# A change to a kernel

A Trainium2 kernel in raw Bass. Each change is traced through the code before it is run; then its result is given, and at the end why.

## The inputs

From the reference program:

~~~python
D_MODEL = 2048
BATCH = 1
SEQ = 512
DEPTH = 2
DEC_BATCH = 8
DEC_SEQ = 1
PAST_LEN = 2048
PAGE_SIZE = 128
HEAD_DIM = 128
H_A = D_MODEL // (2 * HEAD_DIM)
G_A = 2
R_A = H_A // G_A
CMP_BLOCK = 32
CMP_HID = 256
SEL_BLOCK = 64
N_SEL = 16
WINDOW = 512
H_B = D_MODEL // (2 * HEAD_DIM)
G_B = 2
R_B = H_B // G_B
H_IDX = 16
D_IDX = 128
TOPK_MAX = 256
D_CONV = D_MODEL
CONV_W = 3
N_BUCKETS = 32
REL_MAX_DIST = 1024
Q_BLOCK = 128
RMS_EPS = 1e-6
NEG = -1e30
SEL_FORCE = 1e4
N_ATT = (DEPTH + 1) // 2
N_CONV = DEPTH // 2
ATT_SPLIT = (H_A * HEAD_DIM,) + (G_A * HEAD_DIM,) * 6 + (3 * H_A, H_A * HEAD_DIM, H_B * HEAD_DIM, G_B * HEAD_DIM, G_B * HEAD_DIM, H_IDX * D_IDX, H_IDX, D_IDX, H_B * HEAD_DIM)
P_ATT = sum(ATT_SPLIT)
D_ATT_OUT = (H_A + H_B) * HEAD_DIM
kernel_name = 'hybrid_nsa_dsa_shortconv_decoder_step'
~~~

The reference program's inputs, by name, type and shape:

~~~text
x_prompt: float32 [1, 512, 2048]
x_sample: float32 [8, 1, 2048]
cache_nsa_cmp_k: float32 [1, 160, 128, 2, 128]
cache_nsa_cmp_v: float32 [1, 160, 128, 2, 128]
cache_nsa_slc_k: float32 [1, 160, 128, 2, 128]
cache_nsa_slc_v: float32 [1, 160, 128, 2, 128]
state_nsa_win_k: float32 [1, 8, 512, 2, 128]
state_nsa_win_v: float32 [1, 8, 512, 2, 128]
cache_dsa_k: float32 [1, 160, 128, 2, 128]
cache_dsa_v: float32 [1, 160, 128, 2, 128]
cache_dsa_idx_k: float32 [1, 160, 128, 128]
state_conv: float32 [1, 8, 2, 2048]
page_table: int32 [8, 16]
c_prompt: float32 [1, 2048]
c_sample: float32 [8, 2048]
w_ada: float32 [2, 2048, 6144]
b_ada: float32 [2, 6144]
norm_g: float32 [2, 2048]
rel_bias: float32 [32, 16]
w_in_att: float32 [1, 2048, 8360]
w_out_att: float32 [1, 2048, 2048]
cmp_pe_k: float32 [1, 32, 128]
cmp_w1_k: float32 [1, 4096, 256]
cmp_w2_k: float32 [1, 256, 128]
cmp_pe_v: float32 [1, 32, 128]
cmp_w1_v: float32 [1, 4096, 256]
cmp_w2_v: float32 [1, 256, 128]
w_in_conv: float32 [1, 2048, 8192]
conv_w: float32 [1, 3, 2048]
conv_b: float32 [1, 2048]
w_out_conv: float32 [1, 2048, 2048]
final_norm_g: float32 [2048]
~~~

## The kernel

This version passes the check below. Parts that the changes do not touch are left out, as marked.

~~~python
from contextlib import ExitStack, contextmanager
import concourse.bass as bass
from concourse import mybir
F32 = mybir.dt.float32
F32R = mybir.dt.float32r
I32 = mybir.dt.int32
ALU = mybir.AluOpType
ACT = mybir.ActivationFunctionType
AX = mybir.AxisListType.X
P = 128
D = 2048
KT = D // P
T = 512
TT = T // P
NS = 8
# ... lines 16 to 18 left out
G = 2
NH = 8
NI = 16
PAST = 2048
PG = 16
# ... lines 24 to 35 left out
QA, KC, VC, KS, VS, KW, VW, ZA, QB, KB, VB, QI, KI, ZB, GW = 0, 8, 10, 12, 14, 16, 18, 20, 28, 36, 38, 40, 56, 57, 65
# ... lines 37 to 51 left out
class Kernel:
# ... lines 53 to 55 left out
        self.psum = ctx.enter_context(nc.psum_tensor("psum", [P, 8, 512], F32))
    def sb(self, name, shape, dt=F32, ctx=None):
        return (ctx or self.ctx).enter_context(self.nc.sbuf_tensor(name, shape, dt))
    def sem(self, name):
        handle = self.nc.alloc_semaphore(name=f"{name}_{self.stages}")
        if self.stages:
            self.stage_sems.append(handle)
# ... lines 63 to 81 left out
        return self.nc.dram_tensor(name, shape, F32, kind="Internal").ap()
class Split:
    def __init__(self, k, entry=None, turns=1):
# ... lines 85 to 87 left out
        self.high, self.used = k.sem("sp_high"), k.sem("sp_used")
    def hi(self, act, s, j=0):
        k, n = self.k, self.entry(s)
        act.wait_ge(k.w_in[n % 4], j * (16 * self.turns) + 16 * (n // 4 + 1))
        act.wait_ge(self.used, j * 4 + (s + 1))
# ... lines 93 to 97 left out
    def matmuls(self, pe, s, j, banks, ready=None):
# ... lines 99 to 101 left out
        for kt in range(KT):
# ... lines 103 to 107 left out
        mm.then_inc(self.used, 1)
    def part(self, pe, s, banks, kts, ready):
# ... lines 110 to 113 left out
        for kt in kts:
# ... lines 115 to 118 left out
        if kts[-1] == KT - 1:
            mm.then_inc(self.used, 1)
    def pair(self, pe, s, banks, ready):
        k = self.k
        for step in range(KT + 4):
            for i, kt in ((0, step), (1, step - 4)):
# ... lines 125 to 136 left out
                if kt == KT - 1:
                    mm.then_inc(self.used, 1)
# ... lines 139 to 143 left out
class Ada:
    def __init__(self, k, ctx, bank, tag):
        self.k, self.bank = k, bank
        self.rows_kept, self.turned, self.kept = (k.sem(f"ada_{n}") for n in ("rows_kept", "turned", "kept"))
# ... lines 148 to 151 left out
    def slot(self, pe, n, q, c, j=0, turns=0):
        k = self.k
        if q == 0:
            pe.wait_ge(self.rows_kept, j + (c + 1))
        pe.wait_ge(k.w_in[n % 4], j * (16 * turns) + 16 * (n // 4 + 1))
        for a in range(4):
            mm = pe.matmul(k.psum[32 * a:32 * a + 32, self.bank, :], k.c32[:, q * 4 + a, :], k.w[:, n % 4, a * 512:(a + 1) * 512], start=(q == 0), stop=(q == 3))
        mm.then_inc(k.w_free[n % 4], 1)
    def keep_rows(self, act, n, c, j=0, turns=0):
        act.wait_ge(self.k.w_free[n % 4], j * turns + (n // 4 + 1))
        act.wait_ge(self.turned, j + (c + 1))
        act.activation(self.rows[:, :], self.k.psum[:, self.bank, :], ACT.Copy).then_inc(self.rows_kept, 1)
    def turn(self, pe, c, j=0):
        k = self.k
        pe.wait_ge(self.rows_kept, j + (c + 2))
        pe.wait_ge(self.kept, j + (c + 1))
# ... lines 168 to 170 left out
    def add_bias(self, dve, at, c, j=0):
        k = self.k
        dve.wait_ge(self.turned, j + (c + 2))
        dve.tensor_tensor(k.adaT[:, at, :], k.psum[:, self.bank + 1, 0:4 * C9].rearrange("p (f c) -> p f c", c=C9), k.vT[:, at].unsqueeze(2).broadcast_to([P, 4, C9]), ALU.add).then_inc(self.kept, 1)
class Norm:
    def __init__(self, k, layer, ctx, hp=None, buffers=None):
        self.k, self.layer, self.hp = k, layer, hp
        self.at, self.steps = 48 * layer, 0
# ... lines 179 to 203 left out
    def then(self, ins):
# ... lines 205 to 207 left out
    def stats(self, dve, count=KT + 2, bank=0):
        k, step, then = self.k, self.step, self.then
# ... lines 210 to 215 left out
        dve.wait_ge(step, then(dve.reciprocal(t[:, :], rs[:, :])))
        dve.wait_ge(step, then(dve.tensor_tensor(rs[:, :], t[:, :], t[:, :], ALU.mult)))
        dve.wait_ge(step, then(dve.tensor_tensor(rs[:, :], rs[:, :], v[:, :], ALU.mult)))
        dve.wait_ge(step, then(dve.tensor_scalar(rs[:, :], rs[:, :], -0.5, 1.5, ALU.mult, ALU.add)))
        dve.wait_ge(step, then(dve.tensor_tensor(rs[:, :], rs[:, :], t[:, :], ALU.mult)))
# ... lines 221 to 225 left out
    def sample_rows(self, dve, kts):
        k, step, then, n = self.k, self.step, self.then, kts.stop - kts.start
        hs = self.hs[:, kts, :]
        dve.wait_ge(step, then(dve.tensor_tensor(hs, k.xT[:, kts, T:TC], self.rs[:, T:TC].unsqueeze(1).broadcast_to([P, n, NS]), ALU.mult)))
        dve.wait_ge(step, then(dve.tensor_tensor(hs, hs, self.ab[:, kts, 1:C9], ALU.mult)))
        dve.tensor_tensor(hs, hs, k.adaT[:, self.at + kts.start:self.at + kts.stop, 1:C9], ALU.add).then_inc(self.scaled, 1)
    def group(self, dve, g):
        k, hp, hs = self.k, self.hp, self.hs
        kts = slice(4 * g, 4 * g + 4)
        dve.wait_ge(self.step, self.then(self.scales(dve, kts)))
# ... lines 236 to 255 left out
def stage_front(k):
    nc, ps = k.nc, k.psum
# ... lines 258 to 261 left out
    with ExitStack() as ctx:
# ... lines 263 to 271 left out
        with nc.Block() as block:
            @block.sync
            def _(sp):
                def slot(n):
                    m, q = divmod(n, 4)
                    load_weights(k, sp, front_entry(n), k.i["w_ada"][0, q * 512:(q + 1) * 512, m % 2 * D + m // 2 * 512:m % 2 * D + m // 2 * 512 + 512])
# ... lines 278 to 302 left out
            def _(pe):
                ada.start(pe)
                pe.sem_inc(norm.sum_mm, 2)
                pe.sem_inc(sp_.used, 2)
# ... lines 307 to 312 left out
                pe.transpose(ps[:, 7, 96:208], vecs[:, :], k.ident[0:112, 0:112]).then_inc(vec_turned, 1)
# ... lines 314 to 385 left out
            def _(dve):
# ... lines 387 to 400 left out
                for g in range(4):
                    for m in {1: (4,), 2: (5,), 3: (6, 7)}.get(g, ()):
                        add(m)
                    dve.wait_ge(ada.kept, 2 * g + 3)
# ... lines 405 to 408 left out
def stage_project(k):
    nc, ps = k.nc, k.psum
# ... lines 411 to 430 left out
    with ExitStack() as ctx:
# ... lines 432 to 436 left out
        with nc.Block() as block:
            @block.sync
            def _(sp):
                w = k.i["w_in_att"]
                def body(j, seg):
                    first, _, col, layer, acol = seg
# ... lines 443 to 458 left out
            def _(pe):
# ... lines 460 to 466 left out
                def body(j, seg):
                    first = seg[0]
                    for s in range(4):
# ... lines 470 to 472 left out
                        if s % 2:
                            for q in (s - 1, s):
                                ada.slot(pe, ada_entry(4 * first + q), q, first, j, 2)
# ... lines 476 to 485 left out
            def _(act):
                def step(t, j, first=False, last=False):
                    if not last and t >= 2:
                        sp_.hi(act, t + 1, j)
                    act.wait_ge(sp_.used, j * 4 + (t + 3))
# ... lines 491 to 527 left out
            def _(dve):
                def step(t, j, first=False, last=False):
                    if not last and t >= 2:
                        sp_.lo(dve, t + 1, j)
                    dve.wait_ge(sp_.used, j * 4 + (t + 3))
# ... lines 533 to 584 left out
def stage_rows_and_index(k):
    nc, ps = k.nc, k.psum
# ... lines 587 to 589 left out
    table_in, turned, kept = (k.sem(f"rw_{n}") for n in ("table_in", "turned", "kept"))
# ... lines 591 to 593 left out
    mm_done, relu_done, added, cut = (k.sem(f"ip_{n}") for n in ("mm", "relu", "added", "cut"))
# ... lines 595 to 598 left out
    with ExitStack() as ctx:
# ... lines 600 to 611 left out
        with nc.Block() as block:
            @block.sync
            def _(sp):
# ... lines 615 to 630 left out
                for n in range(SRC, NT):
                    sp.wait_ge(turned, n - SRC + 1)
                    load_tile(n)
                    for h in heads_after.get(n - 1, []):
# ... lines 635 to 643 left out
            def _(pe):
# ... lines 645 to 653 left out
                for n, (tile, name) in enumerate(tiles):
                    pe.wait_ge(tile_in[n % SRC], 16 * (n // SRC + 1))
                    if n:
                        pe.wait_ge(kept, 2 * n)
                    for g in range(parts(name)):
                        for i in range(TT):
                            at = i * 256 + g * P
                            pe.transpose(ps[:, at // 512, at % 512:at % 512 + P], src[:, n % SRC, g, i * P:(i + 1) * P], k.ident)
                        mm = pe.transpose(ps[0:NS, 2, g * P:(g + 1) * P], src[:, n % SRC, g, T:TC], k.ident)
# ... lines 663 to 665 left out
                    for h in heads_after.get(n, []):
# ... lines 667 to 670 left out
            def _(act):
# ... lines 672 to 676 left out
                act.wait_ge(kept, 2)
                nc.scalar.activation(k.gw[:, :, 0:NGA], k.gw[:, :, 0:NGA], ACT.Exp, scale=-1.0).then_inc(k.s_sig, 1)
                nc.scalar.activation(k.gws[:, 0:NGA], k.gws[:, 0:NGA], ACT.Exp, scale=-1.0).then_inc(k.s_sig, 1)
                for n, (tile, name) in enumerate(tiles):
                    if name:
                        width = P * parts(name)
                        act.wait_ge(kept, 2 * (n + 1))
# ... lines 684 to 687 left out
                        if name[:3] == "win":
                            out_s = out_s[:, :, WIN - 1:WIN]
                        act.dma_start(out_s.rearrange(flat_s), rows_s[:, n % 2, 0:width]).then_inc(rows_out[n % 2], 16)
                    for h in heads_after.get(n, []):
# ... lines 692 to 703 left out
            def _(dve):
                def add(h):
                    dve.wait_ge(relu_done, PIECES * (h + 1))
                    dve.wait_ge(added, h + 2)
                    for i in range(TT):
                        ins = dve.scalar_tensor_tensor(out=sc[:, off(i):off(i + 1)], in0=rl[:, h % 2, off(i):off(i + 1)], scalar=k.gw[:, i, NGA + h:NGA + h + 1],
                                                       in1=sc[:, off(i):off(i + 1)], op0=ALU.mult, op1=ALU.add)
                    ins.then_inc(added, 1)
                def queries():
                    dve.wait_ge(got, 16)
                    dve.wait_ge(zero, 2)
                    for pad, tile in ((k.qpa, QA), (k.qpb, QB)):
                        for s in range(NS):
                            at = s * 64 + s % 4 * NH
                            own = pad[:, at:at + 72].rearrange("p (g h) -> p g h", g=G)[:, :, 0:4]
                            dve.tensor_scalar(own, k.sT[:, tile:tile + NH, s].rearrange("p (g h) -> p g h", g=G), SCALE, None, ALU.mult).then_inc(step, 1)
# ... lines 720 to 722 left out
                for n, (tile, name) in enumerate(tiles):
# ... lines 724 to 726 left out
                    if not name:
                        dve.tensor_copy(k.gw[:, :, 0:NGA], whole[:, :, 0:NGA])
                        dve.tensor_copy(k.gw[:, :, NGA:NGW], whole[:, :, WI_ROW:WI_ROW + NI]).then_inc(kept, 1)
                        dve.tensor_copy(k.gws[:, 0:NGA], ps[0:NS, 2, 0:NGA])
                        dve.tensor_copy(k.gws[:, NGA:NGW], ps[0:NS, 2, WI_ROW:WI_ROW + NI]).then_inc(kept, 1)
# ... lines 732 to 734 left out
                    dve.tensor_copy(rows[:, n % 2, :, 0:width], whole[:, :, 0:width]).then_inc(kept, 1)
                    dve.tensor_copy(rows_s[:, n % 2, 0:width], ps[0:NS, 2, 0:width]).then_inc(kept, 1)
# ... lines 737 to 746 left out
                    for h in heads_after.get(n - 1, []):
# ... lines 748 to 777 left out
def stage_index_sample(k):
    nc, ps = k.nc, k.psum
    arrived = [k.sem("is_arrived0"), k.sem("is_arrived1")]
    turned, kept, used, qcopy, relu_done, summed, scored, step = (k.sem(f"is_{n}") for n in
        ("turned", "kept", "used", "qcopy", "relu", "summed", "scored", "step"))
    with ExitStack() as ctx:
        pg = k.sb("is_pages", [P, 2, PG, P], ctx=ctx)
        kt = k.sb("is_keys", [P, 2, PAST], ctx=ctx)
# ... lines 786 to 788 left out
        with nc.Block() as block:
# ... lines 790 to 797 left out
            def _(pe):
                pe.sem_inc(turned, 8)
                pe.sem_inc(used, 2)
                pe.sem_inc(kept, 2)
# ... lines 802 to 806 left out
                def turn_keys(j2, s):
                    pe.wait_ge(arrived[s % 2], (j2 + s - s % 2) * (8 * PG) + 16 * PG)
                    for c in range(4):
                        pe.wait_ge(kept, j2 * 4 + (4 * s + c + 1))
                        for g in range(4):
                            mm = pe.transpose(ps[:, 5 + c % 2, g * P:(g + 1) * P], pg[:, s % 2, c * 4 + g, :], k.ident)
                        mm.then_inc(turned, 1)
                def add_logits(j2, s):
                    pe.wait_ge(qcopy, j2 + (s + 1))
                    pe.wait_ge(kept, j2 * 4 + (4 * s + 6))
                    for c in range(4):
                        mm = pe.matmul(ps[:, c, :], qs[:, s % 2, :], kt[:, s % 2, c * 512:(c + 1) * 512], start=False, stop=True, skip_group_check=True)
                    mm.then_inc(used, 1)
                turn_keys(0, 0)
                with pe.Fori(0, NS // 2 - 1) as j:
                    for s in range(2):
                        turn_keys(j * 2, s + 1)
                        add_logits(j * 2, s)
                turn_keys(0, NS - 1)
                add_logits(0, NS - 2)
                add_logits(0, NS - 1)
# ... lines 828 to 832 left out
            def _(act):
# ... lines 834 to 837 left out
                act.wait_ge(used, NS + 2)
# ... lines 839 to 843 left out
            def _(dve):
                with dve.Fori(0, NS // 2) as j:
                    for b in range(2):
                        dve.wait_ge(used, j * 2 + (b + 1))
                        dve.tensor_copy(qs[:, b, :], k.qpi[:, bass.ds(j * 256 + b * P, P)]).then_inc(qcopy, 1)
                        for c in range(4):
                            dve.wait_ge(turned, j * 8 + (8 + 4 * b + c + 1))
                            dve.tensor_copy(kt[:, b, c * 512:(c + 1) * 512], ps[:, 5 + c % 2, :]).then_inc(kept, 1)
# ... lines 852 to 861 left out
def stage_compress(k):
    nc, ps = k.nc, k.psum
    names = ("w", "prompt", "pe_turned", "pe_kept", "parts", "parts_kept", "pe_mm", "bias", "turned", "kept", "picked_p", "picked_s", "hid", "x", "exp",
             "act", "step", "hid_turned", "hid_kept", "out", "done", "arrived0", "arrived1")
    sems = [k.sem("cz_" + n) for n in names]
    w_got, prompt_in, pe_turned, pe_kept, parts, parts_kept, pe_mm, bias, turned, kept, picked_p, picked_s, hid, x_done, exp_done, act_done, step, hid_turned, hid_kept, out_mm, done, arr0, arr1 = sems
    arrived = [arr0, arr1]
    KINDS = "kv"
    LAST = 2 * NS + 1
    def kind_of(n):
        return KINDS[n] if n < 2 else KINDS[(n - 2) // NS]
    with ExitStack() as ctx:
# ... lines 874 to 879 left out
        xt = k.sb("cz_xt", [P, 2, CB, G * NCB], ctx=ctx)
        xp = xt[:, 1, :, :].rearrange("p l c -> p (l c)").rearrange("p (i c) -> p i c", i=G)[:, :, 0:G * T]
# ... lines 882 to 885 left out
        with nc.Block() as block:
            @block.sync
            def _(sp):
                for i, which in enumerate(KINDS):
                    sp.dma_start(pe_n[:, i, :], k.i["cmp_pe_" + which][0]).then_inc(w_got, 16)
                    sp.dma_start(w2[:, i, :, :], k.i["cmp_w2_" + which][0].rearrange("(c d) n -> d c n", d=P)).then_inc(w_got, 16)
                for i, t in enumerate((KC, VC)):
                    sp.dma_start(xp[:, i, :].rearrange("p (g c) -> p g c", g=G), k.proj[t:t + 2, :, 0:T].rearrange("g p c -> p g c")).then_inc(prompt_in, 16)
                for i, which in enumerate(KINDS):
# ... lines 895 to 899 left out
            def _(pe):
                pe.sem_inc(turned, 8)
                pe.sem_inc(kept, 2)
                pe.wait_ge(w_got, 64)
                for i in range(2):
                    mm = pe.transpose(ps[:, 6, i * CB:(i + 1) * CB], pe_n[:, i, :], k.ident[0:CB, 0:CB])
# ... lines 906 to 908 left out
                for i, which in enumerate(KINDS):
# ... lines 910 to 920 left out
                def turn_hidden(j2, n):
                    pe.wait_ge(act_done, j2 + (n + 1))
                    for c in range(2):
                        mm = pe.transpose(ps[:, 6, c * P:(c + 1) * P], hc[:, c * P:(c + 1) * P], k.ident)
                    mm.then_inc(hid_turned, 1)
                def second(j2, n):
                    i = KINDS.index(kind_of(n))
# ... lines 928 to 934 left out
                def turn_rows(j2, m, c8):
# ... lines 936 to 938 left out
                    pe.wait_ge(kept, j2 * 8 + (8 * m + c8 + 1))
                    for g in range(G):
                        for q in range(2):
                            mm = pe.transpose(ps[:, 4 + c % 2, g * 256 + q * P:g * 256 + (q + 1) * P], pg[:, hf, 2 * c + q, g * P:(g + 1) * P], k.ident)
                    mm.then_inc(turned, 1)
                TURN = {3: 2, 8: 3, 13: 4, 17: 5, 22: 6, 26: 7}
                def unit(j2, m, last=False):
# ... lines 946 to 948 left out
                    pe.wait_ge(kept, j2 * 8 + (8 * m + 2))
# ... lines 950 to 982 left out
            def _(act):
                def copy(o, i):
                    return nc.scalar.activation(o, i, ACT.Copy)
                def keep_rows(j2, m, banks):
                    for c in banks:
                        act.wait_ge(turned, j2 * 8 + (8 * m + c + 9))
                        to = xt[:, m % 2, :, :].rearrange("p l (g n) -> p g n l", g=G)[:, :, c * 8:(c + 1) * 8, :]
                        copy(to, ps[:, 4 + c % 2, :].rearrange("p (g n l) -> p g n l", g=G, l=CB)).then_inc(kept, 1)
# ... lines 991 to 1026 left out
            def _(dve):
                def silu(j2, n):
                    i, base = KINDS.index(kind_of(n)), j2 * 2 + (2 * n + 1)
# ... lines 1030 to 1044 left out
                def pick(j2, n, scores, rounds, picked):
                    W = len(scores)
                    for q in range(rounds):
                        at = j2 * (2 * W * rounds) + 2 * W * (rounds * n + q)
# ... lines 1049 to 1052 left out
                        for i, (sc, b) in enumerate(scores):
                            dve.wait_ge(picked, at + (W + i + 1))
# ... lines 1055 to 1087 left out
def stage_attend_samples(k):
    nc, ps = k.nc, k.psum
    KINDS, VALUES = ("win", "slc", "dsa"), ("slc", "win", "dsa")
    PHASES = [(kind, 0) for kind in KINDS] + [(kind, 1) for kind in VALUES]
    INFO = {"slc": (0, PG, "cache_nsa_slc_k", "cache_nsa_slc_v", KS, "slc_v_s", 1),
            "win": (0, WIN // P, "state_nsa_win_k", "state_nsa_win_v", KW, "win_v_s", 2),
            "dsa": (1, PG, "cache_dsa_k", "cache_dsa_v", KB, "dsa_v_s", None)}
    vnew_in, turned, kept, used, padded, vused, o_kept, o_turned, added = (
        k.sem("at_" + n) for n in ("vnew", "turned", "kept", "used", "padded", "vused", "o_kept", "o_turned", "added"))
    top, maxed, top_all, shifted, topped, exped, summed, sum_all, rated, prob, diag, pt_mm, placed = (
        {kind: k.sem(f"at_{n}_{kind}") for kind in KINDS}
        for n in ("top", "maxed", "top_all", "shifted", "topped", "exp", "summed", "sum_all", "rated", "prob", "diag", "pt", "placed"))
    cs_mm, cs_step, cs_exp, cs_grouped, cs_out, cs_kept = (k.sem(f"cs_{n}") for n in ("mm", "step", "exp", "grouped", "out", "ct_kept"))
    arrived = k.arrived
    fills = [(kind, kv, f) for kind, kv in PHASES for f in range(NS * INFO[kind][1] // 8)]
    fill_of = {what: n for n, what in enumerate(fills)}
    shows, seen = [], [0] * SLOTS
    for n, (kind, _, _) in enumerate(fills):
        seen[n % SLOTS] += 16 * (2 if kind == "win" else 8)
        shows.append(seen[n % SLOTS])
    chunk0, run0, total, runs_all = {}, {}, 0, 0
    for kind in KINDS:
        chunk0[kind] = total
        total += NS * INFO[kind][1] // 2
# ... lines 1112 to 1118 stand in the diff
        kt = k.sb("at_kt", [P, 2, G, PAST], ctx=ctx)
        p = k.sb("at_p", [P, 2, 512], ctx=ctx)
        pts_all = k.sb("at_pts", [P, NS, PG, 32], ctx=ctx)
        pts_win = k.sb("at_ptw", [P, NS, WIN // P, 32], ctx=ctx)
        pns = k.sb("at_pns", [NS, 2, NS, 32], ctx=ctx)
        vnew = k.sb("at_vn", [NS, len(KINDS), 256], ctx=ctx)
        o = k.sb("at_o", [P, 2, 256], ctx=ctx)
        st = k.sb("at_st", [P, len(KINDS), 4, 2], ctx=ctx)
        tops = k.sb("at_tops", [2, 4, 32], ctx=ctx)
        pn = k.sb("at_pn", [32, len(KINDS), 2], ctx=ctx)
        pd = k.sb("at_pd", [32, len(KINDS), 2, NS], ctx=ctx)
        cs_p, cs_pt = p[0:NS * NH, 0, 0:2 * NCB].rearrange("r (a n) -> r a n", a=2), p[:, 1, 0:NS * NH]
        cs_st = k.sb("cs_stat", [NS * NH, 4], ctx=ctx)
        best = k.sb("cs_best", [NS * G, 8], ctx=ctx)
        def width(kind):
            return INFO[kind][1] * P // 4
        def logits(kind):
            if kind == "win":
                return ps[:, 7, 256:512].rearrange("p (a n) -> p a n", a=2)
            return ps[:, 0:2, :] if kind == "slc" else ps[:, 5:7, :]
        def pages_of(kind):
            return pts_win if kind == "win" else pts_all
        def slot(n):
            b = n % SLOTS
            return (k.w[:, b, :] if b < 4 else more[:, b - 4, :]).rearrange("p (a d) -> p a d", d=256)
        def fill(eng, n):
            if n >= SLOTS:
# ... lines 1146 to 1148 left out
                else:
                    eng.wait_ge(vused, run0[kind] + (2 * f + 2 if kind == "win" else f + 1))
            kind, kv, f = fills[n]
            name = INFO[kind][2 + kv]
            if kind == "win":
                for i in range(2):
                    eng.dma_start(slot(n)[:, 4 * i:4 * i + 4, :], k.i[name][0, 2 * f + i].rearrange("(n p) g d -> p n (g d)", p=P)).then_inc(arrived[n % SLOTS], 16)
            else:
                load_pages(k, eng, k.i[name], slot(n), arrived[n % SLOTS], f // 2, f % 2 * 8, 8)
        with nc.Block() as block:
            @block.sync
            def _(sp):
                for n in range(NEAR_FILLS, SLOTS, 2):
                    fill(sp, n)
                for i, kind in enumerate(KINDS):
                    src = k.o[INFO[kind][5]]
                    sp.dma_start(vnew[:, i, :], (src[0, :, WIN - 1] if kind == "win" else src[0, :, 0]).rearrange("s g d -> s (g d)")).then_inc(vnew_in, 16)
# ... lines 1166 to 1174 left out
            def _(pe):
                def start_new(kind):
                    mixer, ktile = INFO[kind][0], INFO[kind][4]
                    qp, to = (k.qpa, k.qpb)[mixer], ps[0:32, MISC[kind], :]
                    pe.matmul(to[:, 0:2], k.tabs[:, mixer, 0:32], k.hot[:, O_S + PAST:O_S + PAST + 1].broadcast_to([32, 2]), start=True, stop=True)
                    if kind == "dsa":
                        for sh in range(2):
                            pe.matmul(to[:, sh:sh + 1], k.const[0:NS, C_E8 + 32 * sh:C_E8 + 32 * sh + 32], k.mask_s[:, PAST:PAST + 1], start=False, stop=True, skip_group_check=True)
                    for s in range(NS):
                        for g in range(G):
                            pe.matmul(to[:, s // 4:s // 4 + 1], qp[:, (s * G + g) * 32:(s * G + g + 1) * 32], k.sT[:, ktile + g, s:s + 1], start=False, stop=True, skip_group_check=True)
                def start_logits(kind):
                    mixer, W = INFO[kind][0], width(kind)
                    hot0 = O_S + PAST - 4 * W
                    tab = k.tabs[:, mixer, 0:32]
                    to = logits(kind)
                    if kind == "win":
                        for c in range(4):
                            pe.matmul(to[32 * c:32 * c + 32], tab, k.hot[:, hot0 + c * W:hot0 + (c + 1) * W].unsqueeze(1).broadcast_to([32, 2, W]), start=True, stop=True)
                    else:
                        for sh in range(2):
                            for c in range(4):
                                pe.matmul(to[32 * c:32 * c + 32, sh, :], tab, k.hot[:, hot0 + c * W:hot0 + (c + 1) * W], start=True, stop=True)
                    if kind == "dsa":
                        for sh in range(2):
                            for c in range(4):
                                pe.matmul(to[32 * c:32 * c + 32, sh, :], k.const[0:NS, C_E8 + 32 * sh:C_E8 + 32 * sh + 32], k.mask_s[:, c * W:(c + 1) * W], start=False, stop=True, skip_group_check=True)
                def add_selection():
                    to = logits("slc")
                    for sh in range(2):
                        for c in range(4):
                            pe.matmul(to[32 * c:32 * c + 32, sh, :], k.const[0:NS * G, C_RT + 32 * sh:C_RT + 32 * sh + 32], k.msel[:, c * 8:(c + 1) * 8].unsqueeze(2).broadcast_to([NS * G, 8, 64]), start=False, stop=True, skip_group_check=True)
                    for sh in range(2):
                        pe.matmul(ps[0:32, MISC["slc"], sh:sh + 1], k.const[0:NS * G, C_RT + 32 * sh:C_RT + 32 * sh + 32], k.msel[:, 32:33], start=False, stop=True, skip_group_check=True)
                def compressed_logits():
                    pe.wait_ge(cs_step, 1)
                    pe.matmul(ps[0:NS * NH, 5, 0:NCB], k.tabs[:, 0, :], k.hot[:, O_C:O_C + NCB], start=True, stop=True)
                    for n in range(NS * G):
                        at = n // (4 * G) * 32
                        mm = pe.matmul(ps[at:at + 32, 5, 0:NCB], k.qpa[:, n * 32:(n + 1) * 32], k.kcmp[:, n // G + 1, (n % G) * NCB:(n % G + 1) * NCB], start=False, stop=True, skip_group_check=True)
                    mm.then_inc(cs_mm, 1)
                def compressed_groups():
                    pe.wait_ge(cs_step, 5)
                    pe.matmul(ps[0:NS * G, 6, 0:NCB], k.const[0:NS * NH, C_R16:C_R16 + NS * G], cs_p[:, 0, :], start=True, stop=True).then_inc(cs_grouped, 1)
                def compressed_outputs():
                    pe.wait_ge(cs_step, 8)
                    pe.transpose(ps[:, 5, 0:NS * NH], cs_p[:, :, :].rearrange("r a n -> r (a n)"), k.ident[0:NS * NH, 0:NS * NH]).then_inc(cs_out, 1)
                    pe.wait_ge(cs_kept, 1)
                    for n in range(NS * G):
                        s, g = n // G, n % G
# ... lines 1225 to 1251 stand in the diff
                def spread_tops(kind):
                    pe.wait_ge(top_all[kind], 1)
                    pe.matmul(ps[:, MISC[kind], 140:142], tops[:, :, :].rearrange("a c r -> a (c r)"), k.const[0:2, C_ID:C_ID + 2], start=True, stop=True).then_inc(shifted[kind], 1)
                def add_sums(kind):
                    pe.wait_ge(summed[kind], 1)
                    pe.matmul(ps[:, MISC[kind], 144:146], k.const[:, C_SUM:C_SUM + P], st[:, KINDS.index(kind), 2, :], start=True, stop=True).then_inc(sum_all[kind], 1)
                def turn_probabilities(kind):
                    pe.wait_ge(prob[kind], 2)
                    to = logits(kind)
                    for sh in range(2):
                        for b in range(width(kind) // P):
                            mm = pe.transpose(to[:, sh, b * P:(b + 1) * P], p[:, sh, b * P:(b + 1) * P], k.ident)
                    mm.then_inc(pt_mm[kind], 1)
                    pe.wait_ge(diag[kind], 2)
                    for sh in range(2):
                        mm = pe.transpose(ps[0:NS, MISC[kind], 148 + 32 * sh:180 + 32 * sh], pd[:, KINDS.index(kind), sh, :], k.ident[0:32, 0:32])
                    mm.then_inc(pt_mm[kind], 1)
                def add_values(kind, s):
                    i, npg = KINDS.index(kind), INFO[kind][1]
# ... lines 1271 to 1274 left out
                    pe.matmul(to[96:128], pns[:, int(kind == "win"), s, :], vnew[:, i, :], start=True, stop=False)
                    for a in range(npg):
# ... lines 1277 to 1280 left out
                        mm = pe.matmul(to[at:at + 32], pages_of(kind)[:, s, a, :], slot(n)[:, (s * npg + a) % 8, :], start=(a < 3), stop=(a >= npg - 4))
                        if a % 8 == 7 or a == npg - 1:
                            mm.then_inc(vused, 1)
                def turn_out(kind, s):
                    pe.wait_ge(o_kept, VALUES.index(kind) * NS + s + 1)
                    for g in range(G):
                        mm = pe.matmul(ps[:, OUT[kind], (g * NS + s) * NH:(g * NS + s + 1) * NH], o[:, s % 2, g * P:(g + 1) * P], k.const[:, C_S4:C_S4 + NH], start=True, stop=True)
                    mm.then_inc(o_turned, 1)
                def beside_keys(kind, s):
                    if s == 1:
                        turn_tops(kind)
                    if s == 2:
                        spread_tops(kind)
                    if s == 5:
                        add_sums(kind)
                    if s == 6:
                        turn_probabilities(kind)
                def values(kind, beside):
                    pe.wait_ge(placed[kind], 3 if kind == "win" else 9)
                    for s in range(NS):
                        add_values(kind, s)
                        if s:
                            turn_out(kind, s - 1)
                        if beside and s == 0:
                            turn_tops(beside)
                        if beside and s == 1:
                            spread_tops(beside)
                        if beside and s == 4:
                            add_sums(beside)
                        if beside and s == 5:
                            turn_probabilities(beside)
                    turn_out(kind, NS - 1)
                compressed_logits()
                start_new("win")
# ... lines 1315 to 1322 stand in the diff
                        start_new("slc")
# ... lines 1324 to 1347 stand in the diff
                values("win", None)
                values("dsa", None)
            @block.scalar
            def _(act):
                def exponentials(kind):
                    i, W = KINDS.index(kind), width(kind)
                    if i:
                        act.wait_ge(pt_mm[KINDS[i - 1]], 1)
                    act.wait_ge(topped[kind], 1)
                    for sh in range(2):
                        nc.scalar.activation(p[:, sh, 0:W], logits(kind)[:, sh, :], ACT.Exp, bias=st[:, i, 1, sh:sh + 1], accum_out=st[:, i, 2, sh:sh + 1]).then_inc(exped[kind], 1)
                    for sh in range(2):
                        nc.scalar.activation(pn[:, i, sh:sh + 1], ps[0:32, MISC[kind], sh:sh + 1], ACT.Exp, bias=st[0:32, i, 1, sh:sh + 1]).then_inc(exped[kind], 1)
                after = {fill_of["slc", 0, 5] + 6: "win", fill_of["dsa", 0, 5] + 6: "slc", fill_of["slc", 1, 3] + 6: "dsa"}
                for n in range(1, len(fills), 2):
                    if n >= NEAR_FILLS:
                        fill(act, n)
                    if n == 1:
                        act.wait_ge(cs_step, 3)
# ... lines 1367 to 1373 left out
            def _(dve):
# ... lines 1375 to 1389 left out
                def selection():
                    dve.wait_ge(cs_grouped, 1)
                    dve.wait_ge(cs_step, 6)
                    dve.tensor_reduce(k.msel[:, 0:NCB // 2], ps[0:NS * G, 6, 0:NCB].rearrange("p (n r) -> p n r", r=2), AX, ALU.add).then_inc(cs_step, 1)
# ... lines 1394 to 1404 left out
                        dve.max(best[:, :], k.msel[:, :]).then_inc(cs_step, 1)
                        dve.wait_ge(cs_step, n + 1)
                        settle(k, dve)
                        dve.match_replace(k.msel[:, :], best[:, :], k.msel[:, :], TAKEN).then_inc(cs_step, 1)
                        n += 2
                    dve.wait_ge(cs_step, n)
                    dve.tensor_scalar(k.msel[:, :], k.msel[:, :], TAKEN, NEG, ALU.not_equal, ALU.mult)
                def compressed_outputs():
                    R = NS * NH
                    dve.wait_ge(cs_out, 2)
                    for g in range(G):
                        def cols(t):
                            return t.rearrange("p (s h) -> p s h", h=NH)[:, :, g * 4:(g + 1) * 4]
                        dve.tensor_copy(cols(k.oS[:, 0, :]), cols(ps[:, 6 - g, 256:256 + R])).then_inc(cs_step, 1)
                def keep_keys(kind, s):
                    tb, u = INFO[kind][1] // 2, KINDS.index(kind) * NS + s
                    if u >= 2:
                        dve.wait_ge(used, u - 1)
# ... lines 1423 to 1429 stand in the diff
                    dve.reduce_max(st[:, i, 0, :], logits(kind), AX).then_inc(top[kind], 1)
                    dve.wait_ge(top[kind], 1)
                    dve.tensor_tensor(st[0:32, i, 0, :], st[0:32, i, 0, :], ps[0:32, MISC[kind], 0:2], ALU.max).then_inc(top[kind], 1)
                def all_tops(kind):
                    dve.wait_ge(maxed[kind], 1)
                    dve.tensor_reduce(tops[:, :, :], ps[0:2, MISC[kind], 8:8 + P].rearrange("p (c r) -> p r c", c=4).unsqueeze(1).broadcast_to([2, 4, 32, 4]), AX, ALU.max).then_inc(top_all[kind], 1)
                def shifts(kind):
                    dve.wait_ge(shifted[kind], 1)
                    dve.tensor_scalar(st[:, KINDS.index(kind), 1, :], ps[:, MISC[kind], 140:142], -1.0, None, ALU.mult).then_inc(topped[kind], 1)
                def sums(kind):
                    i = KINDS.index(kind)
                    dve.wait_ge(exped[kind], 4)
                    dve.tensor_tensor(st[0:32, i, 2, :], st[0:32, i, 2, :], pn[:, i, :], ALU.add).then_inc(summed[kind], 1)
                def probabilities(kind):
                    i, W, gate = KINDS.index(kind), width(kind), INFO[kind][6]
                    rate = st[:, i, 3, :]
                    dve.wait_ge(sum_all[kind], 1)
                    dve.reciprocal(rate, ps[:, MISC[kind], 144:146]).then_inc(rated[kind], 1)
# ... lines 1448 to 1451 left out
                    for sh in range(2):
                        dve.tensor_scalar(p[:, sh, 0:W], p[:, sh, 0:W], st[:, i, 3, sh:sh + 1], None, ALU.mult).then_inc(prob[kind], 1)
# ... lines 1454 to 1456 left out
                def place(kind):
                    i, npg = KINDS.index(kind), INFO[kind][1]
# ... lines 1459 to 1461 left out
                    if kind == "dsa":
                        dve.wait_ge(vused, run0["win"])
                    for sh in range(2):
                        for b in range(kb):
                            dve.tensor_copy(pages_of(kind)[:, 4 * sh:4 * sh + 4, b:npg:kb, 0:NH], logits(kind)[:, sh, b * P:(b + 1) * P].rearrange("p (c s h) -> p s c h", c=4, h=NH)).then_inc(placed[kind], 1)
                    dve.tensor_copy(pns[:, int(kind == "win"), :, 0:NH], ps[0:NS, MISC[kind], 148:212].rearrange("p (s h) -> p s h", h=NH)).then_inc(placed[kind], 1)
                def keep_out(kind, s):
                    v = VALUES.index(kind) * NS + s
                    dve.wait_ge(vused, run0[kind] + (s + 1) * (1 if kind == "win" else 2))
# ... lines 1471 to 1473 left out
                def add_out(kind):
                    i, mixer = KINDS.index(kind), INFO[kind][0]
                    dve.wait_ge(o_turned, (VALUES.index(kind) + 1) * NS)
                    for g in range(G):
                        def heads(t):
                            return t.rearrange("p (s h) -> p s h", h=NH)[:, :, g * 4:(g + 1) * 4]
                        own, to = heads(ps[:, OUT[kind], g * NS * NH:(g + 1) * NS * NH]), heads(k.oS[:, mixer, :])
                        if kind == "dsa":
                            dve.tensor_copy(to, own).then_inc(added, 1)
                        else:
                            dve.tensor_tensor(to, own, to, ALU.add).then_inc(added, 1)
# ... lines 1485 to 1497 left out
                def beside_keys(kind, s):
                    if s == 0:
                        own_tops(kind)
                    if s == 1:
                        all_tops(kind)
                    if s == 2:
                        shifts(kind)
                    if s == 4:
                        sums(kind)
                    if s == 5:
                        probabilities(kind)
                    if s == 6:
                        place(kind)
                compressed_tops()
                for s in range(NS):
                    keep_keys("win", s)
# ... lines 1514 to 1519 left out
                for s in range(NS):
                    keep_keys("slc", s)
                    beside_keys("win", s)
                for s in range(NS):
                    keep_keys("dsa", s)
                    beside_keys("slc", s)
                keep_outs("slc", "dsa")
                place("dsa")
                add_out("slc")
                keep_outs("win", None)
                add_out("win")
                keep_outs("dsa", None)
                add_out("dsa")
                dve.wait_ge(added, 6)
def prompt_programs(k, mixer, buffers, before=None):
    nc, ps = k.nc, k.psum
# ... lines 1536 to 1538 left out
    HG = NH // G
# ... lines 1540 to 1543 left out
    names = ("in0", "in1", "in2", "in3", "scaled", "qk", "added", "neg", "exp", "recip", "prob", "turned", "kept", "pv", "head", "fin",
             "cqk", "cstep", "csub", "cexp", "cprob", "cturned", "ckept", "cmask", "vc")
    sems = [k.sem("pa_" + n + "AB"[mixer]) for n in names]
    in0, in1, in2, in3, scaled, qk, added, neg, exped, recip, prob, turned, kept, pv, head, fin, cqk, cstep, csub, cexp, cprob, cturned, ckept, cmask_set, vc_out = sems
# ... lines 1548 to 1552 left out
    def sync(sp):
# ... lines 1554 to 1566 left out
        if A:
            for g in range(G):
                sp.dma_start(k.vcmp_rows[g], k.vcmp[g * NCB:g * NCB + 16, 0, :]).then_inc(vc_out, 16)
            with sp.Fori(0, G) as g:
# ... lines 1571 to 1582 left out
    def tensor(pe):
# ... lines 1584 to 1586 left out
        pe.sem_inc(kept, 2)
# ... lines 1588 to 1591 left out
        with pe.Fori(0, G) as g:
            for t in range(U + DV):
# ... lines 1594 to 1604 left out
                if DT <= t < U + DT:
                    v = t - DT
                    r, i, br = units[v]
                    if A and v % UH == 0:
                        pe.wait_ge(cprob, g * HG + (r + 1))
                        pe.wait_ge(ckept, g * HG + (r + 1))
                        for ii in range(TT):
                            mm = pe.transpose(ps[0:16, 7, ii * P:(ii + 1) * P], lc[:, ii, :], k.ident)
                        mm.then_inc(cturned, 1)
                    pe.wait_ge(prob, g * U + (v + 1))
                    pe.wait_ge(kept, g * U + (v + 1))
                    for c in range(i + 1):
                        mm = pe.transpose(ps[:, 2 + v % 2, c * P:(c + 1) * P], sc[:, v % ring, c * P:(c + 1) * P], k.ident)
                    mm.then_inc(turned, 1)
                if t >= DV:
# ... lines 1620 to 1627 left out
                    pe.wait_ge(kept, g * U + (v + 3))
                    for c in range(i + 1):
                        mm = pe.matmul(ps[:, o, i * P:(i + 1) * P], hv[:, r % SL, br, c, :], pt[:, v % ring, c * P:(c + 1) * P],
                                       start=(not A and v % UH == 0 and c == 0), stop=True, skip_group_check=True)
                    mm.then_inc(pv, 1)
    def scalar(act):
# ... lines 1634 to 1636 left out
        with act.Fori(0, G) as g:
            scale_q(g, 0)
            for t in range(U + DT):
# ... lines 1640 to 1650 left out
                if t >= DT:
# ... lines 1652 to 1659 left out
                    nc.scalar.activation(pt[:, v % ring, 0:P * (i + 1)], ps[:, 2 + v % 2, 0:P * (i + 1)], ACT.Copy).then_inc(kept, 1)
    def vector(dve):
        def logits(g, t):
            r, i, br = units[t]
            n = P * (i + 1)
            s = sc[:, t % ring, 0:n]
            dve.wait_ge(qk, g * U + (t + 1))
            if t >= ring:
                dve.wait_ge(turned, g * U + (t - ring + 1))
            bias = ht[:, r % SL, T - n:T]
            if A:
                settle(k, dve)
                dve.tensor_tensor_reduce(s, ps[:, t % 2, 0:n], bias, 1.0, TAKEN, ALU.add, ALU.max, st[:, t % ring, 0:1]).then_inc(added, 1)
                dve.wait_ge(added, g * U + (t + 3))
            else:
                dve.tensor_tensor(s, ps[:, t % 2, 0:n], bias, ALU.add).then_inc(added, 1)
                dve.wait_ge(added, g * U + (t + 3))
                settle(k, dve)
                dve.tensor_tensor_reduce(s, s, k.mask[:, off(i):off(i + 1)], 1.0, TAKEN, ALU.add, ALU.max, st[:, t % ring, 0:1]).then_inc(cstep, 1)
                dve.wait_ge(cstep, g * U + (t + 1))
            dve.tensor_scalar(st[:, t % ring, 1:2], st[:, t % ring, 0:1], -1.0, None, ALU.mult).then_inc(neg, 1)
# ... lines 1681 to 1731 left out
        with dve.Fori(0, G) as g:
            for t in range(U + DV + 1):
                if t < U:
                    r = units[t][0]
                    logits(g, t)
# ... lines 1737 to 1749 left out
    def gpsimd(pool):
# ... lines 1751 to 1757 left out
        with pool.Fori(0, G) as g:
# ... lines 1759 to 1806 left out
class Out:
# ... lines 1808 to 1813 left out
    def load_y(self, sp, kt, stored=None):
# ... lines 1815 to 1871 left out
    def updates(self, dve, between=None, following=None):
        k, sp_, t0, layer, t_ = self.k, self.sp_, self.t0, self.layer, self.t
        sums = self.norm.sq
        def update(s, j=0):
            f = j * 4 + s
            dve.wait_ge(sp_.used, j * 4 + (t0 + s + 3))
# ... lines 1878 to 1895 left out
        if between:
            between()
# ... lines 1898 to 1909 left out
def stage_out(k):
    nc = k.nc
    sp_ = Split(k)
    with ExitStack() as ctx:
        norm = Norm(k, 1, None, None, k.norm_buffers)
        out = Out(k, 0, ctx, sp_, 0, norm, k.y_ring)
        with nc.Block() as block:
# ... lines 1917 to 1924 left out
            def _(pe):
                pe.sem_inc(sp_.used, 2)
# ... lines 1927 to 1949 left out
def stage_conv(k):
    nc, ps = k.nc, k.psum
# ... lines 1952 to 1955 left out
    f_fin, f_turned, f_kept = (k.sem("fi_" + n) for n in ("fin", "turned", "kept"))
# ... lines 1957 to 1959 left out
    with ExitStack() as ctx:
# ... lines 1961 to 1973 left out
        with nc.Block() as block:
# ... lines 1975 to 2004 left out
            def _(pe):
                for s in range(4):
                    pe.sem_inc(freed[s], 1)
                pe.sem_inc(sp_.used, 2)
                pe.wait_ge(state_in, 16)
                for kt in range(KT):
                    mm = pe.transpose(ps[:, 4, kt * 16:(kt + 1) * 16], sn[:, kt * P:(kt + 1) * P], k.ident[0:16, 0:16])
# ... lines 2012 to 2024 left out
                for kt in range(KT):
                    mm = pe.transpose(ps[0:2 + NS, 4 + kt // 4, (kt % 4) * P:(kt % 4 + 1) * P], cu[:, kt, :], k.ident)
# ... lines 2027 to 2029 left out
                for g in range(4):
                    pe.wait_ge(f_fin, 4 * g + 4)
                    for i in range(TT + 1):
# ... lines 2033 to 2035 left out
                        for q in range(4):
                            mm = pe.transpose(ps[0:w, m % 8, q * P:(q + 1) * P], k.xT[:, 4 * g + q, i * P:i * P + w], k.ident)
# ... lines 2038 to 2043 left out
            def _(act):
                act.dma_start(sn, k.i["state_conv"][0].rearrange("s w d -> (s w) d")).then_inc(state_in, 16)
                act.dma_start(k.o["conv_s"][0, :, 0], k.i["state_conv"][0, :, 1]).then_inc(stored, 16)
                def channels(j, b, first=False, last=False):
# ... lines 2048 to 2051 left out
                    act.wait_ge(sp_.used, j * 4 + (t + 3))
                    nc.scalar.activation(two(hh[:, :]), halves(0), ACT.Copy).then_inc(freed[0], 1)
                    sp_.hi(act, t + 2, j)
                    act.wait_ge(sp_.used, j * 4 + (t + 4))
# ... lines 2056 to 2058 left out
                    act.wait_ge(sp_.used, j * 4 + (t + 6))
# ... lines 2060 to 2090 left out
            def _(dve):
                N = 8
                def channels(j, b, first=False, after=lambda: None):
# ... lines 2094 to 2104 left out
                    dve.wait_ge(sp_.used, j * 4 + (t + 5))
# ... lines 2106 to 2159 left out
        k.ident = k.const[:, C_ID:C_ID + P]
# ... lines 2161 to 2264 left out
def kernel(**inputs):
# ... lines 2266 to 2270 left out
    for name, a in list(inputs.items()) + list(shape_constants().items()):
        a = _np.ascontiguousarray(a)
        arrays[f"in_{name}"] = a
        ins[name] = nc.dram_tensor(f"in_{name}", a.shape, mybir.dt.from_np(a.dtype), kind="ExternalInput").ap()
# ... lines 2275 to 2279 left out
~~~

## The check

Each version is built for the chip and then run in the instruction-level simulator with its race detector on. The run must end, and the outputs must be finite and agree with the reference within bounds. A version can fail by a data race, a semaphore race, a deadlock, NaN or inf, wrong values, a read of memory that it has not written, or a refusal by the build. The simulator fills memory that was never written with NaN and refuses most reads of bytes that still belong to an earlier tile.

## Change 1, to the kernel above

~~~diff
--- before.py
+++ after.py
@@ -1112,7 +1112,15 @@
     for kind in VALUES:
         run0[kind] = runs_all
         runs_all += NS * (1 if kind == "win" else 2)
-    MISC, OUT = {"slc": 2, "dsa": 7, "win": 7}, {"slc": 0, "dsa": 5, "win": 1}
+    TURN_BANKS = {"win": (3, 4), "slc": (3, 4, 6), "dsa": (3, 4, 7)}
+    turn_at, turn_after, taken = [], [], {}
+    for kind in KINDS:
+        for c in range(NS * INFO[kind][1] // 2):
+            bank = TURN_BANKS[kind][c % len(TURN_BANKS[kind])]
+            turn_at.append(bank)
+            turn_after.append(taken.get(bank))
+            taken[bank] = len(turn_at)
+    MISC, OUT = {"slc": 2, "dsa": 2, "win": 7}, {"slc": 0, "dsa": 5, "win": 1}
     CS_STEPS = 14
     with ExitStack() as ctx:
         more = k.sb("at_slots", [P, SLOTS - 4, 2048], ctx=ctx)
@@ -1225,27 +1233,30 @@
                         at = s * NH + g * 4
                         mm = pe.matmul(ps[:, 6 - g, 256 + at:256 + at + 4], k.vcmp[g * NCB:(g + 1) * NCB, s + 1, :], cs_pt[g * NCB:(g + 1) * NCB, at:at + 4], start=True, stop=True)
                     mm.then_inc(cs_out, 1)
-                def turn_keys(kind, s):
+                def turn_keys(kind, s, then=None):
                     npg = INFO[kind][1]
+                    between = {0: 0, 1: 1} if kind == "win" else {2: 0, 5: 1}
                     for c in range(npg // 2):
                         q = chunk0[kind] + s * (npg // 2) + c
                         n = fill_of[kind, 0, (s * npg + 2 * c) // 8]
                         at = (s * npg + 2 * c) % 8
                         if at == 0:
                             pe.wait_ge(arrived[n % SLOTS], shows[n])
-                        if q >= 2:
-                            pe.wait_ge(kept, q - 1)
+                        if turn_after[q]:
+                            pe.wait_ge(kept, turn_after[q])
                         for g in range(G):
                             for a in range(2):
-                                mm = pe.transpose(ps[:, 3 + q % 2, g * 256 + a * P:g * 256 + (a + 1) * P], slot(n)[:, at + a, g * P:(g + 1) * P], k.ident)
+                                mm = pe.transpose(ps[:, turn_at[q], g * 256 + a * P:g * 256 + (a + 1) * P], slot(n)[:, at + a, g * P:(g + 1) * P], k.ident)
                         mm.then_inc(turned, 1)
-                def add_logits(kind, s):
+                        if then and c in between:
+                            add_logits(*then, between[c])
+                def add_logits(kind, s, g):
                     qp, W, npg = (k.qpa, k.qpb)[INFO[kind][0]], width(kind), INFO[kind][1]
                     pe.wait_ge(kept, chunk0[kind] + (s + 1) * (npg // 2))
-                    for g in range(G):
-                        for c in range(4):
-                            mm = pe.matmul(logits(kind)[32 * c:32 * c + 32, s // 4, :], qp[:, (s * G + g) * 32:(s * G + g + 1) * 32], kt[:, s % 2, g, c * W:(c + 1) * W], start=False, stop=True, skip_group_check=True)
-                    mm.then_inc(used, 1)
+                    for c in range(4):
+                        mm = pe.matmul(logits(kind)[32 * c:32 * c + 32, s // 4, :], qp[:, (s * G + g) * 32:(s * G + g + 1) * 32], kt[:, s % 2, g, c * W:(c + 1) * W], start=False, stop=True, skip_group_check=True)
+                    if g == G - 1:
+                        mm.then_inc(used, 1)
                 def turn_tops(kind):
                     pe.wait_ge(top[kind], 2)
                     pe.transpose(ps[0:2, MISC[kind], 8:8 + P], st[:, KINDS.index(kind), 0, :], k.ident).then_inc(maxed[kind], 1)
@@ -1315,8 +1326,7 @@
                 start_logits("win")
                 turn_keys("win", 0)
                 for s in range(1, NS):
-                    turn_keys("win", s)
-                    add_logits("win", s - 1)
+                    turn_keys("win", s, ("win", s - 1))
                     if s == 1:
                         compressed_groups()
                     if s == 2:
@@ -1324,24 +1334,23 @@
                         start_logits("slc")
                     if s == 4:
                         compressed_outputs()
-                turn_keys("slc", 0)
-                add_logits("win", NS - 1)
                 pe.wait_ge(cs_step, CS_STEPS + 2)
-                start_logits("dsa")
+                turn_keys("slc", 0, ("win", NS - 1))
                 add_selection()
                 for s in range(1, NS):
-                    turn_keys("slc", s)
-                    add_logits("slc", s - 1)
+                    turn_keys("slc", s, ("slc", s - 1))
                     beside_keys("win", s)
-                turn_keys("dsa", 0)
-                add_logits("slc", NS - 1)
                 pe.wait_ge(placed["win"], 3)
+                pe.wait_ge(kept, taken[6])
+                start_logits("dsa")
+                turn_keys("dsa", 0, ("slc", NS - 1))
+                for s in range(1, NS):
+                    turn_keys("dsa", s, ("dsa", s - 1))
+                    beside_keys("slc", s)
+                pe.wait_ge(placed["slc"], 9)
                 start_new("dsa")
-                for s in range(1, NS):
-                    turn_keys("dsa", s)
-                    add_logits("dsa", s - 1)
-                    beside_keys("slc", s)
-                add_logits("dsa", NS - 1)
+                for g in range(G):
+                    add_logits("dsa", NS - 1, g)
                 pe.wait_ge(vnew_in, 16 * len(KINDS))
                 pe.wait_ge(padded, 3)
                 values("slc", "dsa")
@@ -1423,7 +1432,7 @@
                     for c in range(tb):
                         q = chunk0[kind] + s * tb + c
                         dve.wait_ge(turned, q + 1)
-                        dve.tensor_copy(kt[:, s % 2, :, c * 256:(c + 1) * 256], ps[:, 3 + q % 2, :].rearrange("p (g q) -> p g q", g=G)).then_inc(kept, 1)
+                        dve.tensor_copy(kt[:, s % 2, :, c * 256:(c + 1) * 256], ps[:, turn_at[q], :].rearrange("p (g q) -> p g q", g=G)).then_inc(kept, 1)
                 def own_tops(kind):
                     i = KINDS.index(kind)
                     dve.wait_ge(used, (i + 1) * NS)
~~~

### Trace

1. Hunks in order.
 - Tables: `TURN_BANKS`, `turn_at`, `turn_after` and `taken` are new. `MISC["dsa"]` moves from PSUM bank 7 to bank 2.
 - `turn_keys`: the bank becomes `turn_at[q]`, the wait becomes `turn_after[q]`, and `add_logits` is called in between. `add_logits` is split by `g`, with `used` raised only at the last `g`.
 - Window loop: logits of s-1 now run inside the turns of s.
 - Main sequence: the `cs_step` wait moves ahead of `turn_keys("slc", 0)`. `start_logits("dsa")` moves after the slc loop, behind waits on `placed["win"]` and `kept`. `start_new("dsa")` moves after the dsa loop, behind `placed["slc"]`.
 - DVE `keep_keys`: reads `turn_at[q]`.

2. Table values. The win pages are 512/128 = 4, so win has 8·4/2 = 16 chunks (q 0–15), slc has 64 (16–79) and dsa has 64 (80–143). `chunk0` gives 0, 16 and 80, and the lists are built in the same `KINDS` order, so index q matches. `taken[bank] = len(turn_at)` after the append is q+1, exactly the `kept` count that its copy produces.

3. Does `turn_after` hold every bank until its copy is done?
 - Win: q=0 and q=1 have None; q=2 on bank 3 waits for `kept` 1, and q=15 on bank 4 waits for 14.
 - Slc: q=16 on bank 3 waits for 15 (q=14), q=17 on bank 4 waits for 16, q=18 on bank 6 has None, and q=19 on bank 3 waits for 17. The last, c=63, has 63 % 3 = 0, so q=79 is on bank 3.
 - Dsa: q=80 is also on bank 3 and waits for 80, which is the copy of q=79. q=81 on bank 4 waits for the copy of c=61 (q=77), 78. q=82 on bank 7 has None.
 
 DVE raises `kept` on each `tensor_copy` from `ps[:, turn_at[q], :]`, after `turned` reaches q+1. Reuse is covered; only the first uses of banks 6 and 7 need other waits.

4. First use of bank 6 at q=18. Earlier users are the compressed groups (`ps[0:NS * G, 6, 0:NCB]`) and the compressed outputs at columns 256 on. Their printed DVE readers are the `tensor_reduce` in `selection` and the copies in `compressed_outputs`, each copy raising `cs_step`. PE waits for `cs_step` of `CS_STEPS + 2` = 16 ahead of `turn_keys("slc", 0)`. With two copies after 14 steps, that covers both readers. Closed by that moved wait.

5. Can the earlier wait hang? Before it, PE has turned all 16 win chunks and added win logits 0–6, so `used` reaches 7. DVE's win loop at s=7 needs `used` ≥ 6 and `turned` 16; both are met. `compressed_outputs` on DVE needs `cs_out` 2, which PE raised at s=4, and `selection` needs `cs_grouped`, raised after s=1. The exact calls in the DVE win loop are left out, but they stand before the slc loop. No printed wait there needs win logits 7: `own_tops("win")` is in the slc loop. No cycle shows.

6. First use of bank 7 at q=82. Old contents are the win logits at columns 256:512 and the win scratch. The last reader is `place("win")`: two logit copies plus the `pns` copy, 3 increments. PE waits for `placed["win"]` 3 before `turn_keys("dsa", 0)`. ACT's reads of that bank precede through `exped`, `sums`, `sum_all` and `prob`. DVE reaches `place("win")` at slc s=6, fed by PE's `turn_probabilities("win")` after slc turns 6. Dsa scratch no longer lies in bank 7, so the turns there cannot overwrite it.

7. Banks 5 and 6 for dsa logits. `start_logits("dsa")` waits for `kept` ≥ `taken[6]`. The last slc chunk with c % 3 = 2 is c=62, q=78, so the value is 79. `taken` is final by then, and dsa adds no bank 6. Before this, DVE needs `used` 14 for slc s=7 (u=15): win gives 8 and slc 0–5 give 6, all issued in slc turns up to 6. The wait is met, and bank 6 is then free. Bank 5 was released by step 4.

8. Interleaved logits. Win has c of 0 and 1 with `between` {0:0, 1:1}; slc and dsa have c of 0–7 with {2:0, 5:1}. In `turn_keys("slc", 0, ("win", 7))` the chosen map is that of slc, so both g values run. The call is `add_logits("win", 7, 0)`, then g=1, matching the parameters.
 - Each waits for `kept` of `chunk0 + (s+1)·npg/2`: 16 for win 7, 24 for slc 0, 80 for slc 7.
 - Could DVE overwrite `kt[:, s % 2]` between g=0 and g=1? `keep_keys` for u waits for `used` ≥ u-1, the completion of logits u-2, and `used` rises only after g=1. Closed.

9. Deadlock in the middle: at slc s=3, PE turns chunks of s=3 and at c=2 waits for `kept` 40. DVE needs for u=10 (slc s=2) `used` 9, raised in turns of slc 1. Beside work at s=2, `shifts("win")`, needs `shifted`, issued by PE after slc turns 2; those turns need only copies up to s=2, which precede `shifts` on DVE. `own_tops("slc")` at dsa s=0 needs `used` 16, raised in `turn_keys("dsa", 0)` at c=5, whose waits need only earlier keep copies. No cycle.

10. Accumulation bits. By the Trainium skill's PSUM page, `first_mm` clears a whole bank over the quadrants it writes. Between the g halves the transposes go to banks 3, 4, 6 (slc) or 3, 4, 7 (dsa), and the open logits lie in 7 (win), 0–1 (slc) and 5–6 (dsa). During turns of slc 0 the open win logits are in bank 7 while turns use 3, 4, 6. During dsa 0 the open slc logits are in 0–1. No opened sum shares a bank with a turn.

11. Scratch bank 2 for dsa. Slc scratch is there until `place("slc")`: 8 logit copies plus 1, 9 increments. PE waits for `placed["slc"]` 9 before `start_new("dsa")`. DVE gets there at dsa s=6, after PE's `turn_probabilities("slc")` at s=6; PE reaches the wait after turns 7, whose chunks need copies of dsa 7 that follow `place("slc")` on DVE. DVE's u=23 needs `used` 22, reached by dsa logits 5, done in turns 6. No cycle.
 `start_new("dsa")` precedes dsa logits 7, and `own_tops("dsa")`, the same as for the other kinds, waits for `used` 24, so its scratch columns 0:2 are written first.

12. Does bank 2 clash with the value phase? `values("slc", "dsa")` accumulates into `to` in `add_values`, whose bank is on left-out lines. Printed banks are `OUT` 0, 1 and 5, and dsa logits 5 and 6. The bank of `to` cannot be settled here, so no fault rests on it. Turn banks 3, 4 and 7 are drained by then: dsa logits 7 wait for `kept` 144.

13. Slot refills wait on `turned` and `vused`; chunk order and totals are unchanged, so counts still match. ACT's `exponentials` wait on `topped` and `pt_mm`, whose PE order is unchanged. New operands are the same fp32 transposes of one 512-column bank, legal for TensorE.

14. Weighing. The riskiest accesses are the first turns into bank 7 and bank 6, closed by `pe.wait_ge(placed["win"], 3)` and the moved `cs_step` wait, and dsa scratch in bank 2, closed by `placed["slc"]` 9. What remains is the unprinted accumulator bank in `add_values`. No printed line gives a fault, so the forecast is that the version should pass.

Verdict before the run: it passes the check (chance of passing: 82 in 100).

### Result

The version passed the check. It also gave the right result on a Trainium2 chip.

## Why change 1 passed

A near version failed with a data race:

~~~text
PsumBankConflict: PSUM bank conflict (core 0): DVE READ(psum) and the earlier PE WRITE(psum) both use PSUM bank 2, partitions 0-31, and nothing orders them: the earlier instruction is PE instruction #9122 and engine DVE is only synchronized with PE instructions through #9120.
Prior Instruction I-11700 :  PE Matmult out=[dt.float32@psum_set+1408:[[4096, 128], [1, 128]]] in=[dt.float32@const_set:[[570, 128], [1, 128]], dt.float32@at_slots_set+4352:[[8192, 128], [1, 128]]] start_tensor_calc=True stop_tensor_calc=True is_transpose=True tile_size=(128, 128) tile_position=(0, 0) 
[cut]
~~~

From that version to this one:

~~~diff
--- before.py
+++ after.py
@@ -1113,13 +1113,13 @@
         run0[kind] = runs_all
         runs_all += NS * (1 if kind == "win" else 2)
-    TURN_BANKS = {"win": ((3, 3), (4, 4)), "slc": ((3, 3), (4, 4), (6, 6)), "dsa": ((3, 3), (4, 4), (2, 7))}
+    TURN_BANKS = {"win": (3, 4), "slc": (3, 4, 6), "dsa": (3, 4, 7)}
     turn_at, turn_after, taken = [], [], {}
     for kind in KINDS:
         for c in range(NS * INFO[kind][1] // 2):
-            banks = TURN_BANKS[kind][c % len(TURN_BANKS[kind])]
-            turn_at.append(banks)
-            turn_after.append(taken.get(banks))
-            taken[banks] = len(turn_at)
-    MISC, OUT = {"slc": 2, "dsa": 7, "win": 7}, {"slc": 0, "dsa": 5, "win": 1}
+            bank = TURN_BANKS[kind][c % len(TURN_BANKS[kind])]
+            turn_at.append(bank)
+            turn_after.append(taken.get(bank))
+            taken[bank] = len(turn_at)
+    MISC, OUT = {"slc": 2, "dsa": 2, "win": 7}, {"slc": 0, "dsa": 5, "win": 1}
     CS_STEPS = 14
     with ExitStack() as ctx:
@@ -1247,7 +1247,5 @@
                         for g in range(G):
                             for a in range(2):
-                                bank = turn_at[q][g]
-                                col = a * P + (256 if g or bank == 2 else 0)
-                                mm = pe.transpose(ps[:, bank, col:col + P], slot(n)[:, at + a, g * P:(g + 1) * P], k.ident)
+                                mm = pe.transpose(ps[:, turn_at[q], g * 256 + a * P:g * 256 + (a + 1) * P], slot(n)[:, at + a, g * P:(g + 1) * P], k.ident)
                         mm.then_inc(turned, 1)
                         if then and c in between:
@@ -1344,6 +1342,5 @@
                     beside_keys("win", s)
                 pe.wait_ge(placed["win"], 3)
-                start_new("dsa")
-                pe.wait_ge(kept, taken[(6, 6)])
+                pe.wait_ge(kept, taken[6])
                 start_logits("dsa")
                 turn_keys("dsa", 0, ("slc", NS - 1))
@@ -1351,4 +1348,6 @@
                     turn_keys("dsa", s, ("dsa", s - 1))
                     beside_keys("slc", s)
+                pe.wait_ge(placed["slc"], 9)
+                start_new("dsa")
                 for g in range(G):
                     add_logits("dsa", NS - 1, g)
@@ -1434,7 +1433,5 @@
                         q = chunk0[kind] + s * tb + c
                         dve.wait_ge(turned, q + 1)
-                        b0, b1 = turn_at[q]
-                        own = ps[:, b0, :].rearrange("p (g q) -> p g q", g=G) if b0 == b1 else ps[:, b0:b1 + 1:b1 - b0, 256:512]
-                        dve.tensor_copy(kt[:, s % 2, :, c * 256:(c + 1) * 256], own).then_inc(kept, 1)
+                        dve.tensor_copy(kt[:, s % 2, :, c * 256:(c + 1) * 256], ps[:, turn_at[q], :].rearrange("p (g q) -> p g q", g=G)).then_inc(kept, 1)
                 def own_tops(kind):
                     i = KINDS.index(kind)
~~~

The easiest place to break was PSUM bank 2. The slc scratch lives there, and DVE reads it in `own_tops("slc")`, `all_tops` and the later steps while PE goes on turning dsa keys. This version keeps turns out of it with `"dsa": (3, 4, 7)`. The dsa scratch enters it only after `pe.wait_ge(placed["slc"], 9)`, when 8 logit copies and the `pns` copy are done. Bank 7 is free for turns after `pe.wait_ge(placed["win"], 3)`.

The near version turned dsa keys into `(2, 7)`. Its message names a PE transpose at offset 1408 = 2·512 + 384, which is bank 2, column 384: the `col` of g=0, a=1. DVE read bank 2, partitions 0-31, synchronized only through #9120, with the transpose #9122. Likely the read is in `own_tops("slc")`, and PE was already on the first dsa chunk of s=1 (the 8 chunks of s=0 copied). Keeping to columns 256:512 did not help.

The rule: two engines must be ordered per bank and quadrant, not per column. It comes from the message and the Trainium skill's PSUM page, which measured collisions at disjoint columns on trn2.

The trace in hindsight. Step 11 decided it, with steps 3 and 6: bank 2 takes dsa scratch only behind `placed["slc"]` 9, bank 7 is turned into only behind `placed["win"]` 3, and no turn uses bank 2. The recounts agree: 16, 64 and 64 chunks, `taken[6]` = 79, `used` 14, 22 and 24, `kept` 144. Steps 4, 5, 12 and 13 leaned on left-out lines: the compressed calls on DVE, the accumulator bank of `add_values`, the refill waits. The run settles these doubts for this version in the checker, and the chip gave the right result.

To carry over. When keys or scratch move to other PSUM banks, list for each bank every DVE or ACT read or write still to come while PE writes there, and demand a wait per bank and quadrant; disjoint columns do not separate two engines.
